# A change to a kernel

A Trainium2 kernel in raw Bass for eight cores. Each change is traced through the code before it is run; then its result is given, and at the end why.

## The inputs

From the reference program:

~~~python
D_MODEL = 2048
BATCH = 32
SEQ = 256
DEPTH = 4
DEC_BATCH = 8
DEC_SEQ = 4096
PAST_LEN = 256
GRID_W = 64
EPS = 1e-6
POOL_W = 512
POOL_WINDOWS = (2, 4, 8, 16)
POOL_GROUPS = len(POOL_WINDOWS)
POOL_GW = POOL_W // POOL_GROUPS
N_HEADS = 8
N_KV = 2
HEAD_DIM = 128
GQA_G = N_HEADS // N_KV
ATTN_W = N_HEADS * HEAD_DIM
KV_W = N_KV * HEAD_DIM
WINDOW = 128
BLOCK = 128
ROPE_BASE = 10000.0
LRU_W = 512
LRU_BLOCKS = 4
LRU_BW = LRU_W // LRU_BLOCKS
CONV_W = 4
CONV_LEFT = 2
LRU_C = 8.0
N_BRANCH = 3
IN_SPLITS = (POOL_W, POOL_W, ATTN_W, KV_W, KV_W, ATTN_W, LRU_W, LRU_W, N_BRANCH * D_MODEL)
IN_W = sum(IN_SPLITS)
IN_OFFSETS = tuple(sum(IN_SPLITS[:i + 1]) for i in range(len(IN_SPLITS) - 1))
kernel_name = 'hybrid_diffusion_prefix_pool_swa_rglru_step'
F32 = jnp.float32
def setup_inputs(seed: int = 0) -> dict:
    key = jax.random.key(seed)
    ks = jax.random.split(key, 24)
    nrm = lambda i, shape, s: jax.random.normal(ks[i], shape, F32) * s
    a0 = jax.random.uniform(ks[19], (DEPTH, 2, LRU_W), F32, 0.9, 0.999)
    return {
        'x_prompt': nrm(0, (BATCH, SEQ, D_MODEL), 1.0),
        'x_sample': nrm(1, (DEC_BATCH, DEC_SEQ, D_MODEL), 1.0),
        'cache_k': nrm(2, (DEC_BATCH, DEPTH, PAST_LEN, N_KV, HEAD_DIM), 1.0),
        'cache_v': nrm(3, (DEC_BATCH, DEPTH, PAST_LEN, N_KV, HEAD_DIM), 1.0),
        'state_lru': nrm(4, (DEC_BATCH, DEPTH, 2, LRU_W), 0.5),
        'c': nrm(5, (DEC_BATCH, D_MODEL), 1.0),
        'c_ctx': nrm(6, (D_MODEL,), 1.0),
        'g_pre': 1.0 + nrm(7, (DEPTH, D_MODEL), 0.02),
        'g_post': 1.0 + nrm(8, (DEPTH, D_MODEL), 0.02),
        'w_ada': nrm(9, (DEPTH, D_MODEL, 3 * D_MODEL), 0.3 * D_MODEL ** -0.5),
        'b_ada': nrm(10, (DEPTH, 3 * D_MODEL), 0.01),
        'w_in': nrm(11, (DEPTH, D_MODEL, IN_W), D_MODEL ** -0.5),
        'w_pool_map': nrm(12, (DEPTH, POOL_GROUPS, POOL_GW, POOL_GW), POOL_GW ** -0.5),
        'pool_scale': 1.0 + nrm(13, (DEPTH, POOL_W), 0.1),
        'attn_sink': nrm(14, (DEPTH, N_HEADS), 0.5),
        'lru_conv_w': nrm(15, (DEPTH, CONV_W, LRU_W), CONV_W ** -0.5),
        'lru_conv_b': nrm(16, (DEPTH, LRU_W), 0.01),
        'lru_gate_w': nrm(17, (DEPTH, 2, 2, LRU_BLOCKS, LRU_BW, LRU_BW), LRU_BW ** -0.5),
        'lru_gate_b': nrm(18, (DEPTH, 2, 2, LRU_W), 0.01),
        'lru_lambda': jnp.log(a0) - jnp.log1p(-a0),
        'w_pool_o': nrm(20, (DEPTH, POOL_W, D_MODEL), POOL_W ** -0.5),
        'w_attn_o': nrm(21, (DEPTH, ATTN_W, D_MODEL), ATTN_W ** -0.5),
        'w_lru_o': nrm(22, (DEPTH, LRU_W, D_MODEL), LRU_W ** -0.5),
        'w_out': nrm(23, (DEPTH, D_MODEL, D_MODEL), D_MODEL ** -0.5),
    }
~~~

## The kernel

This version passes the check below. Parts that the changes do not touch are left out, as marked.

~~~python
import numpy as np
import ml_dtypes
import concourse.bass as bass
import concourse.mybir as mybir
from concourse.bass_utils import run_bass_kernel_spmd
F32 = mybir.dt.float32
BF16 = mybir.dt.bfloat16
ALU = mybir.AluOpType
AF = mybir.ActivationFunctionType
D = 2048
KC = 16
INW = 10752
SEQ = 256
# ... lines 14 to 18 left out
S = 512
# ... lines 20 to 23 left out
class Counts:
# ... lines 25 to 42 left out
    def land(self, name, *events):
        return self._signal(name, 16, events)
# ... lines 45 to 47 left out
    def when(self, *event):
        if not self.final and event not in self.at:
            return self.sem("pe_done"), 1
        name, value = self.at[event]
        return self.sem(name), value
# ... lines 53 to 60 left out
        before, self.empty[b] = self.empty[b], emptied
# ... lines 62 to 65 left out
def carve(tensor, off, shape, dtype):
# ... lines 67 to 73 left out
    elif len(shape) == 3:
        a = a.rearrange("p (a b c) -> p a b c", b=shape[1], c=shape[2])
    return a
def emit(nc, C, final, T, NP, DEPTH):
    assert T % S == 0 and NP % 4 == 0
    C.begin(nc, final)
    tick, land, when = C.tick, C.land, C.when
    TOKS = T + NP * SEQ
    NG = TOKS // S
    NGS = T // S
# ... lines 84 to 89 left out
    xs = din("xs", [T, D])
    xp = din("xp", [NP * SEQ, D])
# ... lines 92 to 106 left out
    ys = dout("ys", [T, D])
    yp = dout("yp", [NP * SEQ, D])
    nk = dout("nk", [NP, DEPTH, SEQ, 256])
    nv = dout("nv", [NP, DEPTH, SEQ, 256])
    nh = dout("nh", [NP, DEPTH, 2, 512])
    xa_s = dscr("xa_s", [T, D])
    xa_p = dscr("xa_p", [NP * SEQ, D])
    hT_d = dscr("hT_d", [2, KC, 128, TOKS], BF16)
    XC_d = dscr("XC_d", [2, 4, 128, TOKS])
    HE_d = dscr("HE_d", [2, 4, 128, TOKS])
    HL_d = dscr("HL_d", [2, 4, 128, TOKS])
    gg_d = dscr("gg_d", [DEPTH, 2, D])
    wb = dscr("wb", [DEPTH, NGRP, 2, 128, 4096], BF16)
    def x_src(l, g):
        t0 = g * S if g < NGS else (g - NGS) * S
        if l == 0:
            tens = xs if g < NGS else xp
        elif (DEPTH - l) % 2 == 0:
# ... lines 125 to 127 left out
        return tens[t0:t0 + S, :]
    def x_dst(l, g):
        t0 = g * S if g < NGS else (g - NGS) * S
# ... lines 131 to 134 left out
        return tens[t0:t0 + S, :]
    def order(l):
        return (list(range(NGS)) if l % 2 == 0 else list(range(NGS))[::-1]) + list(range(NGS, NG))
    class Step:
        def __init__(self, n, l, k, g):
# ... lines 140 to 145 left out
            self.t0 = g * S
            self.so = 0 if self.asc or not self.sample else HALO
            self.base = self.t0 - self.so
            self.lo = max(self.base, 0)
            self.hi = min(self.base + EXT, T) if self.sample else self.t0 + S
# ... lines 151 to 170 left out
        def seq0(self):
            return self.t0 - (3 if self.asc else 2)
        @property
        def conv(self):
            if not self.sample:
                return self.t0, self.t0 + S
            if self.asc:
                return (0 if self.first else self.t0 - 1), (T if self.last else self.t0 + S - 1)
            return (0 if self.last else self.t0 + 2), (T if self.first else self.t0 + S + 2)
# ... lines 180 to 188 left out
    def scans(n):
        out = [("EF"[i], s, s.l + 1, s.d) for i, s in enumerate(e_items(n))]
        if l_item(n):
            out.append(("L", l_item(n), l_item(n).l, l_item(n).d))
        return out
# ... lines 194 to 217 left out
    def slow_sum(n, c):
        jobs = slow_jobs(n)
        return next(((g, i) for i, g in enumerate(jobs) if c == 2 + 4 * i + 4), None)
    def slow_end(n, c):
        jobs = slow_jobs(n)
        return next(((g, i) for i, g in enumerate(jobs) if c == 2 + 4 * i + 5), None)
# ... lines 224 to 232 left out
    KT, V = sb("KT", [2, 1024], BF16), sb("V", [8, 256], BF16)
    U, UL = sb("U", [4, 544]), sb("UL", [4, 520])
    gg, rope = sb("gg", [D]), sb("rope", [2, EXT])
# ... lines 236 to 243 left out
    wg, car = {"E": wgE, "F": wgE, "L": wgL}, {"E": carE, "F": carE, "L": carL}
    way_of = {"E": "E", "F": "E", "L": "L"}
    KTc, Vc, ckb = sb("KTc", [2, 256], BF16), sb("Vc", [2, 256], BF16), sb("ckb", [2, 256], BF16)
    NHs = sb("NHs", [NP * DEPTH * 8])
# ... lines 248 to 252 left out
    K = 1024
# ... lines 254 to 257 left out
    Eb = [at(24 * K + i * K, [512], BF16) for i in range(2)]
    PT = [at(26 * K + i * K, [512], BF16) for i in range(10)]
    HSa, HSb = [at(16 * K, [S]), at(18 * K, [S])], [at(20 * K, [S]), at(22 * K, [S])]
    TA, TB = at(24 * K, [S + 16]), at(24 * K + 2112, [S + 16])
    dB = at(24 * K + 4224, [4, S], BF16)
    SZP = [at(24 * K + 8320 + i * 2 * K, [S]) for i in range(2)]
    sg = [at(i * 2 * K, [S]) for i in range(4)]
    ACC = [at(8 * K + i * 2 * K, [S]) for i in range(2)]
    tm = [at(12 * K + i * 2 * K, [S]) for i in range(2)]
    GX, XCb = at(16 * K, [4, S]), at(24 * K, [2, S], BF16)
    Gr, Gi, Ga = ([at(26 * K + (k * 2 + j) * 2 * K, [S]) for j in range(2)] for k in range(3))
    XCb2 = V[:].rearrange("p a b -> p (a b)")[:, 0:2 * S].rearrange("p (a b) -> p a b", b=S)
    Gr2, Gi2, Ga2 = ([at(4 * K + (k * 2 + j) * 2 * K, [S]) for j in range(2)] for k in range(3))
    def pair_buffers(n, hp):
        return (XCb2, Gr2, Gi2, Ga2) if n < NG and hp else (XCb, Gr, Gi, Ga)
# ... lines 273 to 278 stand in the diff
    Yf = Y[:].rearrange("p a b -> p (a b)").bitcast(F32).rearrange("p (a b) -> p a b", b=D)
    OUT = [Yf[:, i, :] for i in range(2)]
    kvs = [rope[:].rearrange("p a b -> p (a b)")[:, i * 512:(i + 1) * 512] for i in range(2)]
    arow = [at(16 * K + i * 2 * K, [512]) for i in range(2)]
    frow = [UL[:, i, 0:512] for i in range(4)]
    acc = [[UL[:, i * 2 + w, 0:512] for w in range(2)] for i in range(2)]
    brow2, grow2 = rope[:, 0, 0:512], rope[:, 1, 0:512]
    hTf = hT[:].rearrange("p a b -> p (a b)").bitcast(F32)
    xin = [OUT[0], OUT[1], hTf[:, 0:D], hTf[:, D:2 * D]]
    njunk = at(0, [D], BF16)
# ... lines 289 to 294 stand in the diff
    def gbias(l, d, k, n):
        c = 104 + (d * 2 + k) * 4 + n
        return VPT[:, l, c:c + 1]
    def half_in(slot):
        return wr[:, slot, :].rearrange("p (b k c) -> p b k c", b=2, k=KC)
    def prompt_pads(a, width):
        return a.rearrange("p (h c) -> p h c", c=width)
    def blocks(s, qb):
        if not s.sample:
            return [("own", (qb // 2) * 2 + kb, None) for kb in range(2)]
        gq = s.g * 4 + qb
        near = [("own", s.slot((gq + dk) * 128 - s.base), (0, None, 1)[dk + 1])
                for dk in (-1, 0, 1) if 0 <= gq + dk < T // 128]
        return near + [("ctx", cb, None) for cb in range(2)]
    def unit_keys(s, kv, qb):
        n = sum(len(blocks(s, q)) for q in range(qb)) + kv * sum(len(blocks(s, q)) for q in range(4))
        out = []
        for j, (kind, b, mk) in enumerate(blocks(s, qb)):
            k, v = (KT, V) if kind == "own" else (KTc, Vc)
# ... lines 314 to 322 left out
    def masked(s, kv, qb, j):
        n = 0
        for v in range(2):
            for q in range(4):
                for i, (kind, b, mk) in enumerate(blocks(s, q)):
# ... lines 328 to 333 left out
    def pe_program(e):
# ... lines 335 to 345 left out
        def mm(out, pairs, *events):
            last = len(pairs) - 1
            for i, (wt, x) in enumerate(pairs):
# ... lines 349 to 367 left out
        def ada_all(jobs):
            for i, (l, c) in enumerate(jobs):
# ... lines 370 to 412 left out
        def gates(n, X, hp, k, lt):
            if k == 0:
                e.wait_ge(*when("wg", way_of[X], lt))
                e.wait_ge(*when("xcb", n, X, hp))
            for j in range(2):
                p = bank(("g", n, X, hp, k, j), ("g.ev", n, X, hp, k, j))
                mm(p[:], [(wg[X][:, k * 4 + hp * 2 + j, :], pair_buffers(n, hp)[0][:, j, :])], ("g.ps", n, X, hp, k, j))
# ... lines 420 to 438 left out
        def before_main(n, hold):
# ... lines 440 to 443 left out
            for (X, it, lt, d) in scans(n):
                for hp in range(2):
                    for k in range(2):
                        gates(n, X, hp, k, lt)
        def main(n):
# ... lines 449 to 466 left out
            def scores(kv, qb):
                for (st, i) in [(kv, 3)]:
                    e.wait_ge(*when("rp.d" if sample else "rp.q", n, st, i))
                for j, (kT_ap, v_ap, mk, u) in enumerate(unit_keys(s, kv, qb)):
                    p = bank(("s", n, kv, qb, j), ("e", n, kv, qb, j))
                    mm(p[:].rearrange("p (h q) -> p h q", q=128), [(kT_ap, QT[:, :, qb * 128:(qb + 1) * 128])], ("s.ps", n, kv, qb, j))
            def values(kv, qb):
# ... lines 474 to 477 left out
                for j, (kT_ap, v_ap, mk, u) in enumerate(keys):
# ... lines 479 to 484 left out
                for j, (kT_ap, v_ap, mk, u) in enumerate(keys):
# ... lines 486 to 495 left out
            for gi in range(4):
# ... lines 497 to 499 left out
                for i, (a, b) in enumerate(s.ups):
# ... lines 501 to 511 left out
            for kv in range(2):
                for i, (a, b) in enumerate(s.keys):
# ... lines 514 to 520 left out
            for i, (blk, place) in enumerate(s.vblk):
# ... lines 522 to 546 left out
            for c in range(16):
# ... lines 548 to 561 left out
                def gate_pair(k):
                    for (X, it, lt, d) in scans(n):
                        for hp in range(2):
                            if c == G_AT[X] + 2 * hp:
                                gates(n, X, hp, k, lt)
# ... lines 567 to 570 left out
                if c == 0:
# ... lines 572 to 574 left out
                    continue
# ... lines 576 to 623 left out
        e.wait_ge(*when("nh.all"))
        p = bank(("nh",), ("nh.ev",))
        e.transpose(out=p[0:rows, 0:128], in_=NHs[:, 0:rows], identity=ident[:]).then_inc(*tick("pe_done", ("nh.ps",)))
    def act_program(e):
        def act(out, in_, func, *events, **kw):
            e.activation(out=out, in_=in_, func=func, **kw).then_inc(*tick("act_done", *events))
        def ada_rows(jobs):
            for i, (l, c) in enumerate(jobs):
# ... lines 632 to 635 left out
                act(arow[i % 2][0:2, :], banks.of("ada", l, c)[0:2, :], AF.Copy, ("ada.row", l, c))
        def ctx(l):
            e.wait_ge(*when("ctx.ps", l))
            act(KTc[:].rearrange("p a b -> p (a b)"), banks.of("ctx", l)[:].bitcast(BF16)[:, 0:512], AF.Copy, ("ctx.k", l))
        def ul_evict(n, i):
# ... lines 641 to 647 left out
            if s.sample:
                a = s.t0 - s.seq0
                act(UL[:, i, a:a + S], p[:], AF.Copy, ("ul.ev", n, i))
            else:
                act(prompt_pads(UL[:, i, :], 260)[:, :, 2:258], p[:].rearrange("p (h c) -> p h c", c=SEQ), AF.Copy, ("ul.ev", n, i))
        def gates_sigmoid(n, X, hp, s, lt, d):
            _, Gr, Gi, Ga = pair_buffers(n, hp)
            for j in range(2):
                b = hp * 2 + j
                e.wait_ge(*when("g.ps", n, X, hp, 0, j))
                act(Gr[j], banks.of("g", n, X, hp, 0, j)[:], AF.Sigmoid, ("g.ev", n, X, hp, 0, j), bias=gbias(lt, d, 0, b))
            for j in range(2):
                b = hp * 2 + j
                e.wait_ge(*when("g.ps", n, X, hp, 1, j))
                act(Gi[j], banks.of("g", n, X, hp, 1, j)[:], AF.Sigmoid, ("g.ev", n, X, hp, 1, j), bias=gbias(lt, d, 1, b))
        def gates_exp(n, X, hp, s, lt, d):
            _, Gr, Gi, Ga = pair_buffers(n, hp)
            for j in range(2):
                b = hp * 2 + j
                e.wait_ge(*when("g.ev", n, X, hp, 0, j))
                act(Ga[j], Gr[j], AF.Exp, ("ga", n, X, hp, j), scale=spT[:, lt, d * 4 + b:d * 4 + b + 1])
        def gates_cast(n, X, hp, before):
            e.wait_ge(*when("gx.ld", n, X))
# ... lines 671 to 677 stand in the diff
                e.wait_ge(*when("g2", n, X, hp, j))
                act(Gr[j], Gr[j], AF.Sqrt, ("gs", n, X, hp, j), bias=one, scale=-1.0)
        def turn_evict(n, q, l, w):
            for qq in (0, 2):
                e.wait_ge(*when("tr.ps", n, q, qq))
                p = banks.of("tr", n, q, qq)[:]
                p = p if ST[n].l < 0 else p.bitcast(BF16)
                for c4 in range(4):
                    c = qq * 4 + c4
                    act(MG[:, c, q * 128:(q + 1) * 128], p[:, c4 * 128:(c4 + 1) * 128], AF.Identity, ("tr.ev", n, q, qq),
                        scale=Amod[:, l, w, c:c + 1], bias=modT[:, l, c, w:w + 1])
        def turn(n, q):
            s = ST[n]
            if s.l < 0 or s.l + 1 == DEPTH:
                return
            turn_evict(n, q, s.l + 1, s.w)
        def before_main(n):
            s = ST[n]
            for j in range(4):
# ... lines 697 to 700 left out
                act(njunk, xin[j], AF.Square, ("n.ss", n, j), accum_out=ssq[:, col:col + 1], scale=float(D ** -0.5))
# ... lines 702 to 712 left out
            for (X, it, lt, d) in scans(n):
# ... lines 714 to 716 left out
                for hp in range(2):
                    gates_sigmoid(n, X, hp, it, lt, d)
                for hp in range(2):
                    gates_exp(n, X, hp, it, lt, d)
                for hp in range(2):
                    gates_sqrt(n, X, hp)
        def last_pair(n):
            while n >= 0:
                if scans(n):
                    return (n, scans(n)[-1][0], 1)
                n -= 1
            return None
        def main(n):
# ... lines 730 to 732 left out
            def rotated(j):
# ... lines 734 to 738 left out
                for r0 in range(0, 128, 32):
                    act(qsb[j % 2][r0:r0 + 32, 0:b - a], banks.of("rp", n, st, i)[r0 ^ 32:(r0 ^ 32) + 32, 0:b - a], AF.Copy,
                        ("rp.q", n, st, i))
            def plain(st, i, out):
                e.wait_ge(*when("rp.ps", n, st, i))
                act(out, banks.of("rp", n, st, i)[:], AF.Copy, ("rp.q", n, st, i))
            def queries(kv):
                for h in range(4):
                    if sample:
                        rotated(ropes(s).index((kv, h)))
# ... lines 749 to 758 left out
            def exps(kv, qb):
                for j, (kT_ap, v_ap, mk, u) in enumerate(unit_keys(s, kv, qb)):
# ... lines 761 to 771 left out
            def ada_row(al, ac, i):
# ... lines 773 to 777 left out
                act(frow[i % 4][0:2, :], banks.of("ada", al, ac)[0:2, :], AF.Copy, ("ada.row", al, ac))
            e.wait_ge(*when("u.edge", n))
            for gi in range(4):
                for i, (a, b) in enumerate(s.ups):
                    e.wait_ge(*when("up.ps", n, i, gi))
                    p = banks.of("up", n, i, gi)
                    if sample:
                        act(U[:, gi, s.ucol(a):s.ucol(b)], p[:, 0:b - a], AF.Copy, ("up.ev", n, i, gi))
                    else:
                        act(prompt_pads(U[:, gi, :], 272)[:, :, 8:264], p[:].rearrange("p (h c) -> p h c", c=SEQ), AF.Copy,
# ... lines 788 to 794 left out
            if sample:
                e.wait_ge(*when("gx.st", n - 1, "L"))
                for j in range(len(ropes(s)) - 8):
                    rotated(j)
            else:
                for kv in range(2):
                    plain("k", kv, KT[:, kv, 0:S])
            for i, (blk, place) in enumerate(s.vblk):
                e.wait_ge(*when("v.ps", n, i))
                p = banks.of("v", n, i)
                if sample:
                    act(V[:, place, :], p[:, 0:256], AF.Copy, ("v.ev", n, i))
                else:
# ... lines 808 to 810 left out
                    elif k > NGS:
# ... lines 812 to 815 left out
                    act(kvs[i % 2], p[:], AF.Copy, ("v.ev", n, i))
            for gi in range(4):
# ... lines 818 to 820 left out
                elif k or l:
# ... lines 822 to 843 left out
            for c in range(16):
                for b in range(3):
# ... lines 846 to 853 left out
                    for (X, it, lt, d) in scans(n):
                        for hp in range(2):
# ... lines 856 to 858 left out
                            if c == G_AT[X] + 2 * hp and b == 2:
                                gates_sigmoid(n, X, hp, it, lt, d)
                                gates_exp(n, X, hp, it, lt, d)
                            if c == G_AT[X] + 2 * hp + 1 and b == 0:
                                gates_sqrt(n, X, hp)
            def out_evict(q):
                if q >= 2:
                    e.wait_ge(*when("ch.x", n, q - 2))
                for cg in range(4):
                    e.wait_ge(*when("out.ps", n, q, cg))
                    p = banks.of("out", n, q, cg)
                    act(OUT[q % 2][:, cg * 512:(cg + 1) * 512], p[:], AF.Copy, ("out.ev", n, q, cg))
                    if q or cg:
                        e.wait_ge(*when("sq", n, *((q, cg - 1) if cg else (q - 1, 3))))
                    act(junk, p[:], AF.Square, ("sq", n, q, cg), accum_out=ssq[:, q * 4 + cg:q * 4 + cg + 1],
                        scale=float(D ** -0.5))
            def chain(q):
# ... lines 876 to 883 left out
                act(junk2, xio[q % 2], AF.Square, ("ch.q", n, q), accum_out=ssq[:, 20 + q:21 + q], scale=float(D ** -0.5))
                e.wait_ge(*when("ch.q", n, q))
                act(r2, ssq[:, 20 + q:21 + q], AF.Sqrt, ("ch.t", n, q), ("ch.end", n, q), bias=eps)
            for (X, it, lt, d) in scans(n)[-1:]:
# ... lines 888 to 899 left out
        for k in range(DEPTH + 2):
# ... lines 901 to 904 left out
            elif k <= DEPTH:
                act(VPT[:, k - 1, :], p[:, 0:128], AF.Copy, ("vp.ev", k))
            else:
                act(H0T[:], p[:, 0:DEPTH * 8], AF.Copy, ("vp.ev", k))
# ... lines 909 to 922 left out
        e.wait_ge(*when("nh.ps"))
        act(t1[:, 0:128], banks.of("nh")[:, 0:128], AF.Copy, ("nh.ev",))
    def dve_program(e):
        def tt(out, in0, in1, op, *events):
            e.tensor_tensor(out=out, in0=in0, in1=in1, op=op).then_inc(*tick("dve_done", *events))
        def copy(out, in_, *events):
            e.tensor_copy(out=out, in_=in_).then_inc(*tick("dve_done", *events))
        def zero(out, *events):
            e.memset(out, 0.0).then_inc(*tick("dve_done", *events))
        def ada_add(jobs):
            for l, c in jobs:
                e.wait_ge(*when("adat.ps", l, c))
                p = banks.of("adat", l, c)
                for w in range(2):
                    tt(modT[:, l, c * 4:c * 4 + 4, w], p[:, 0:8].rearrange("p (a b) -> p a b", b=2)[:, :, w],
                       VPT[:, l, 32 + c * 4:36 + c * 4], ALU.add, ("ada.ev", l, c))
                if c == 7:
                    e.wait_ge(*when("ada.ev", l, 7))
                    for w in range(2):
                        e.scalar_tensor_tensor(out=Amod[:, l, w, :], in0=modT[:, l, 16:32, w], scalar=1.0,
                                               in1=VPT[:, l, 0:16], op0=ALU.add, op1=ALU.mult).then_inc(
                            *tick("dve_done", ("mod", l)))
        def ada_gate(n, l, c, i):
            e.wait_ge(*when("ada.ps", l, c))
            e.wait_ge(*when("bg.ld", l, c))
# ... lines 948 to 951 left out
            tt(row, banks.of("ada", l, c)[0:2, :], brow2[0:2, :], ALU.add, ("gg.b", l, c))
            e.wait_ge(*when("gg.b", l, c))
            tt(row, row, grow2[0:2, :], ALU.mult, ("gg.row", l, c))
        def slow_products(n, c):
# ... lines 956 to 961 left out
            for k in range(4):
                for w in range(2):
                    kc = h * 4 + k
                    a, f = acc[i][w], cTf[:, kc * 2 + w:kc * 2 + w + 1]
                    if kc:
                        e.wait_ge(*when("slow.k", al, ac, kc - 1, w))
                        e.scalar_tensor_tensor(out=a, in0=w_[:, k, :], scalar=f, in1=a, op0=ALU.mult, op1=ALU.add).then_inc(
# ... lines 969 to 971 left out
        def slow_add(l, c, i):
# ... lines 973 to 976 left out
            e.wait_ge(*when("bg.ld", l, c))
            row = acc[i][0][0:2, :]
            tt(row, banks.of("adat", l, c)[0:2, :], brow2[0:2, :], ALU.add, ("gg.b", l, c))
            e.wait_ge(*when("gg.b", l, c))
            tt(row, row, grow2[0:2, :], ALU.mult, ("gg.row", l, c))
        def ul_save(n):
# ... lines 983 to 989 left out
            copy(ulc[:], UL[:, :, 512:515] if s.asc else UL[:, :, 2:5], ("ul.saved", n))
        def ul_edge(n):
# ... lines 992 to 1004 left out
            elif s.asc:
                copy(UL[:, :, 0:3], ulc[:], ("ul.edge", n))
            else:
                copy(UL[:, :, 514:517], ulc[:], ("ul.edge", n))
# ... lines 1009 to 1012 left out
        def conv(n, b):
# ... lines 1014 to 1022 left out
            else:
                x = lambda j: prompt_pads(UL[:, b, :], 260)[:, :, j:j + SEQ]
                out = xct(n, b)[:, 0:S].rearrange("p (h c) -> p h c", c=SEQ)
            if n >= NG and b >= 2:
                e.wait_ge(*when("xc", n, b - 2))
            elif n < NG and u_item(n - 1):
                e.wait_ge(*when("xc", n - 1, b))
            e.wait_ge(*when("ul.ev", n, b))
            e.tensor_scalar(out=out, in0=x(0), scalar1=cw(l, 0, b), scalar2=VPT[:, l, 100 + b:101 + b], op0=ALU.mult,
                            op1=ALU.add).then_inc(*tick("dve_done", ("cv", n, b, 0)))
            for j in range(1, 4):
                e.wait_ge(*when("cv", n, b, j - 1))
                e.scalar_tensor_tensor(out=out, in0=x(j), scalar=cw(l, j, b), in1=out, op0=ALU.mult, op1=ALU.add).then_inc(
                    *tick("dve_done", ("cv", n, b, j), ("cv.x", n, b)))
        def gates_inputs(n, X, hp):
            _, Gr, Gi, Ga = pair_buffers(n, hp)
            for j in range(2):
# ... lines 1040 to 1046 stand in the diff
            for j in range(2):
                b = hp * 2 + j
                e.wait_ge(*when("gs", n, X, hp, j))
                e.wait_ge(*when("gx", n, X, hp, j))
                tt(Gi[j], Gi[j], Gr[j], ALU.mult, ("gb", n, X, hp, j))
                e.wait_ge(*when("gb", n, X, hp, j))
                if s.sample and s.k:
                    e.wait_ge(*when("car", way_of[X], s.n - 1))
                for h in range(1 if s.sample else 2):
# ... lines 1056 to 1074 stand in the diff
                p = banks.of("tr", n, q, qq)[:]
                p = p if ST[n].l < 0 else p.bitcast(BF16)
                for c4 in range(4):
                    c = qq * 4 + c4
                    e.tensor_scalar(out=MG[:, c, q * 128:(q + 1) * 128], in0=p[:, c4 * 128:(c4 + 1) * 128],
                                    scalar1=Amod[:, l, w, c:c + 1], scalar2=modT[:, l, c, w:w + 1], op0=ALU.mult,
                                    op1=ALU.add).then_inc(*tick("dve_done", ("tr.ev", n, q, qq)))
        def turn(n, q):
            s = ST[n]
            if s.l < 0 or s.l + 1 == DEPTH:
                return
            turn_evict(n, q, s.l + 1, s.w)
        def before_main(n):
            s = ST[n]
            ul_edge(n)
# ... lines 1090 to 1108 left out
            for (X, it, lt, d) in scans(n):
                for hp in range(2):
                    gates_inputs(n, X, hp)
                for hp in range(2):
                    gates_scan(n, X, hp, it, lt, d)
        def last_pair(n):
            while n >= 0:
                if scans(n):
                    return (n, scans(n)[-1][0], 1)
                n -= 1
            return None
        def u_edge(n):
# ... lines 1121 to 1134 left out
            elif s.asc:
                copy(U[:, :, 0:16], U[:, :, 512:528], ("u.edge", n))
            else:
                copy(U[:, :, 512:528], U[:, :, 0:16], ("u.edge", n))
# ... lines 1139 to 1142 left out
        def pool(n):
            s = ST[n]
            own = [(0, 0, S, s.t0 == 0, s.t0 + S == T)] if s.sample else [(0, 0, SEQ, True, True), (272, SEQ, SEQ, True, True)]
# ... lines 1146 to 1151 left out
            for gi in range(4):
# ... lines 1153 to 1155 left out
                for (u0, s0, L, first, last) in own:
# ... lines 1157 to 1161 left out
                    for width, a, b in ((4, TB, TA), (8, TA, TB), (16, TB, TA)):
                        if wv < width:
                            continue
# ... lines 1165 to 1170 left out
                    e.scalar_tensor_tensor(out=dB[:, gi, s0:s0 + L], in0=sums[:, 8:8 + L], scalar=1.0 / wv, in1=u[:, 8:8 + L],
                                           op0=ALU.mult, op1=ALU.subtract).then_inc(*mark(("pool.d", n)))
                    for (flag, which, c0) in ((first, 0, 0), (last, 1, L - 8)):
                        if not flag:
                            continue
                        then()
                        e.tensor_tensor(out=t8[:], in0=sums[:, 8 + c0:16 + c0], in1=edge[:, which, gi * 8:(gi + 1) * 8],
                                        op=ALU.mult).then_inc(*mark())
                        then()
                        e.tensor_tensor(out=dB[:, gi, s0 + c0:s0 + c0 + 8], in0=t8[:], in1=u[:, 8 + c0:16 + c0],
                                        op=ALU.subtract).then_inc(*mark(("pool.d", n)))
        def main(n):
            s = ST[n]
            sample, l, k = s.sample, s.l, s.k
            def rotated(j, outs):
# ... lines 1186 to 1192 left out
                tt(t1[:, 0:m], banks.of("rp", n, st, i)[:, 0:m], rope[:, 0, c:c + m], ALU.mult, ("rp.t1", n, st, i))
                tt(t2[:, 0:m], qsb[j % 2][:, 0:m], rope[:, 1, c:c + m], ALU.mult, ("rp.t2", n, st, i))
                e.wait_ge(*when("rp.t2", n, st, i))
                tt(outs, t1[:, 0:m], t2[:, 0:m], ALU.add, ("rp.n", n, j), ("rp.d", n, st, i))
            def queries(kv):
                j0 = ropes(s).index((kv, 0))
# ... lines 1199 to 1202 left out
            def masks_of(kv, qb):
                for j, (kT_ap, v_ap, mk, u) in enumerate(unit_keys(s, kv, qb)):
                    if mk is None:
                        continue
# ... lines 1207 to 1210 left out
                    tt(PT[u % 10].rearrange("p (h q) -> p h q", q=128), Eb[m % 2].rearrange("p (h q) -> p h q", q=128),
                       masks[:, mk, :].unsqueeze(1).broadcast_to([128, 4, 128]), ALU.mult, ("pt", n, kv, qb, j), ("pt.m", n, m))
            def values(kv, qb):
# ... lines 1214 to 1217 left out
                tt(rec.rearrange("p (h q) -> p h q", q=128), pd[:].rearrange("p (h q) -> p h q", q=128),
# ... lines 1219 to 1223 left out
                tt(rec, po[:], rec, ALU.mult, ("at.o", n, kv, qb))
                e.wait_ge(*when("at.o", n, kv, qb))
                e.wait_ge(*when("za.ev", n, kv, 3))
                tt(Y[:, 4 + kv * 4:8 + kv * 4, qb * 128:(qb + 1) * 128], rec.rearrange("p (h q) -> p h q", q=128),
                   SZ[:, :, qb * 128:(qb + 1) * 128], ALU.mult, ("at.y", n, kv, qb))
            def gated_scan(b):
                e.wait_ge(*when("zl.ev", n, b))
                e.wait_ge(*when("hs.in", n, b))
                tt(HSa[b % 2], HSa[b % 2], HSb[b % 2], ALU.add, ("yl.h", n, b))
                e.wait_ge(*when("yl.h", n, b))
                tt(Y[:, 12 + b, :], SZL[b % 2], HSa[b % 2], ALU.mult, ("yl", n, b))
# ... lines 1235 to 1239 left out
                        if kv:
                            gated_scan(qb - 1)
                values(kv, 3)
                if kv:
                    gated_scan(3)
            u_edge(n)
            ul_edge(n)
            turn(n - 1, 2)
            turn(n - 1, 3)
            e.wait_ge(*when("sc", *last_pair(n - 1), 1))
            if n > NG:
                e.wait_ge(*when("ch.end", n - 1, 3))
                if ST[n - 1].l + 1 < DEPTH:
                    e.wait_ge(*when("tr.ps", n - 1, 3, 3))
            pool(n)
            if sample:
                e.wait_ge(*when("rope", n))
                e.wait_ge(*when("gx.st", n - 1, "L"))
                for j in range(len(ropes(s)) - 8):
                    st, i = ropes(s)[j]
                    a, b = s.keys[i % len(s.keys)]
                    c = s.slot(a) * 128
                    rotated(j, KT[:, i // len(s.keys), c:c + b - a])
            else:
                for i in range(4):
                    e.wait_ge(*when("v.ev", n, i))
                    copy(V[:, i, :], kvs[i % 2][:, 256:512], ("v.cast", n, i))
            if n > NG:
                e.wait_ge(*when("ch.x", n - 1, 3))
            for gi in range(4):
                e.wait_ge(*when("zp.ev", n, gi))
                e.wait_ge(*when("map.ps", n, gi))
                e.scalar_tensor_tensor(out=Y[:, gi, :], in0=banks.of("map", n, gi)[:], scalar=VPT[:, l, 80 + gi:81 + gi],
                                       in1=SZP[gi % 2], op0=ALU.mult, op1=ALU.mult).then_inc(*tick("dve_done", ("map.ev", n, gi)))
# ... lines 1274 to 1285 left out
            for c in range(16):
                for b in range(3):
# ... lines 1288 to 1290 left out
                    if b == 0:
                        if c >= 2:
                            e.wait_ge(*when("mg", n, c - 2))
                        tt(ACC[c % 2], p[:], sg[(c * 3 + b) % 4], ALU.mult, ("mix", n, c, b))
# ... lines 1295 to 1300 left out
                    else:
                        if m >= 2:
                            e.wait_ge(*when("tm", n, m - 2))
                        tt(tm[m % 2], p[:], sg[(c * 3 + b) % 4], ALU.mult, ("mix", n, c, b))
                        e.wait_ge(*when("mix", n, c, b))
                        if b == 1:
                            tt(ACC[c % 2], ACC[c % 2], tm[m % 2], ALU.add, ("tm", n, m))
                        else:
                            e.wait_ge(*when("tm", n, m - 1))
                            tt(MG[:, c, :], ACC[c % 2], tm[m % 2], ALU.add, ("tm", n, m), ("mg", n, c))
                        m += 1
                    for (X, it, lt, d) in scans(n):
                        for hp in range(2):
                            if c == G_AT[X] + 2 * hp and b == 2:
                                gates_inputs(n, X, hp)
                            if c == G_AT[X] + 2 * hp + 1 and b == 1:
                                gates_scan(n, X, hp, it, lt, d)
# ... lines 1318 to 1328 left out
            def chain(q):
# ... lines 1330 to 1338 left out
                e.scalar_tensor_tensor(out=ot, in0=ot, scalar=r1, in1=gg[:], op0=ALU.mult, op1=ALU.mult).then_inc(
# ... lines 1340 to 1342 left out
                tt(xi, xi, ot, ALU.add, ("ch.x", n, q))
# ... lines 1344 to 1364 left out
        copy(ident_b[:], ident[:], ("const.d",))
# ... lines 1366 to 1380 left out
    def pool_program(e):
        todo = []
        def cast(n=1):
            for l, i in todo[:n]:
                e.dma_start(out=wb[l, i].rearrange("h p c -> (h p) c"), in_=w_all[l, i].rearrange("h p c -> (h p) c")).then_inc(
                    *land("cast%d_%d" % (i, l % 2), ("cast", l, i)))
            del todo[:n]
        def gate_load(l, c, before):
# ... lines 1389 to 1392 left out
            e.dma_start(out=brow2[0:2, :], in_=flat[64 * 128 + o:64 * 128 + o + 512].partition_broadcast(2)).then_inc(*land("bg_in"))
            e.dma_start(out=grow2[0:2, :], in_=flat[16 * 128 + o:16 * 128 + o + 512].partition_broadcast(2)).then_inc(
                *land("bg_in", ("bg.ld", l, c)))
        def gate_store(n, l, c):
            e.wait_ge(*when("gg.row", l, c))
            o = (c - 8) * 512
            e.dma_start(out=gg_d[l, :, o:o + 512], in_=frow[ada_jobs(n).index((l, c)) % 4][0:2, :]).then_inc(
                *land("gg_st", ("gg.st", l, c)))
        def gain_load(n):
# ... lines 1402 to 1404 left out
            e.dma_start(out=gg[:], in_=gg_d[s.l, s.w].partition_broadcast(128)).then_inc(*land("gg_in", ("gg", s.l, s.w)))
        def slow_load(n):
            for i, (l, c) in enumerate(slow_jobs(n)):
                if c < 8:
                    continue
# ... lines 1410 to 1416 left out
                e.dma_start(out=brow2[0:2, :], in_=flat[64 * 128 + o:64 * 128 + o + 512].partition_broadcast(2)).then_inc(*land("bg_in"))
                e.dma_start(out=grow2[0:2, :], in_=flat[16 * 128 + o:16 * 128 + o + 512].partition_broadcast(2)).then_inc(
                    *land("bg_in", ("bg.ld", l, c)))
        def slow_store(n):
            for i, (l, c) in enumerate(slow_jobs(n)):
                if c >= 8:
                    e.wait_ge(*when("gg.row", l, c))
                    o = (c - 8) * 512
                    e.dma_start(out=gg_d[l, :, o:o + 512], in_=acc[i][0][0:2, :]).then_inc(*land("gg_st", ("gg.st", l, c)))
        def hT_store(n):
            if u_item(n) is None:
                return
            s = u_item(n)
            e.wait_ge(*when("tr.ev", n - 1, 3, 2))
            e.wait_ge(*when("tr.ev", n - 1, 3, 3))
            e.dma_start(out=hT_d[(s.l + 1) % 2, :, :, s.t0:s.t0 + S].rearrange("c p t -> p c t"), in_=MG[:]).then_inc(
                *land("hT_st", ("hT", n - 1)))
        def conv_store(n):
            s = u_item(n)
            if s is None:
                return
            a, z = s.conv
            for b in range(4):
                e.wait_ge(*when("cv.x", n, b))
                e.dma_start(out=XC_d[(s.l + 1) % 2, b, :, a:z], in_=xct(n, b)[:, 0:z - a]).then_inc(
# ... lines 1442 to 1468 stand in the diff
                    continue
                if any((X, m) for m in range(n) if [1 for (Y_, _, _, _) in scans(m) if Y_ == X]):
                    e.wait_ge(*when("g.ps", n - 1, X, 1, 1, 1))
                e.dma_start(out=wg[X][:].rearrange("p a b -> p (a b)"), in_=w_gate[lt, d]).then_inc(
                    *land("wg_in" + X, ("wg", X, lt)))
        def ctx_keys(l):
            if l:
                e.wait_ge(*when("ctx.ps", l - 1))
            e.dma_start(out=ckb[:], in_=ck[l].rearrange("(b p) c -> p b c", p=128)).then_inc(*land("ckb", ("ckb", l)))
        def ctx_values(l, wait):
            if wait:
                e.wait_ge(*when(*wait))
# ... lines 1481 to 1495 stand in the diff
            if k in (0, NGS):
                if n > NG:
                    e.wait_ge(*when("ch.o", n - 1, 3))
            if k == 0:
                if n > NG:
                    e.wait_ge(*when("map.ps", n - 1, 3))
                e.dma_start(out=wmap_s[:].rearrange("p a b -> p (a b)"), in_=w_map[l]).then_inc(*land("wmap", ("wmap", l)))
            if k in (0, NGS) and n > NG:
                gain_load(n)
            if n > NG:
                hT_store(n)
            else:
                left = len(todo) - len(casts(0))
                cast(left - 9)
# ... lines 1510 to 1516 left out
            if not s.sample:
                for i in range(4):
                    p, r0 = (g - NGS) * 2 + i // 2, (i % 2) * 128
                    e.wait_ge(*when("v.ev", n, i))
                    e.dma_start(out=nk[p, l, r0:r0 + 128, :], in_=kvs[i % 2][:, 0:256]).then_inc(*land("kv_st%d" % (i % 2)))
                    e.dma_start(out=nv[p, l, r0:r0 + 128, :], in_=kvs[i % 2][:, 256:512]).then_inc(
                        *land("kv_st%d" % (i % 2), ("kv.st", n, i)))
            if s.sample:
                e.wait_ge(*when("rp.d", n, 1, 3))
            else:
                e.wait_ge(*when("gx.st", n - 1, "L"))
            for b in range(4):
                if b >= 2:
                    e.wait_ge(*when("yl", n, b - 2))
                if b == 0:
                    e.wait_ge(*when("H", "E", l, g))
                    e.wait_ge(*when("H", "L", l, g))
                e.dma_start(out=HSa[b % 2], in_=HE_d[l % 2, b, :, s.t0:s.t0 + S]).then_inc(*land("hs_in%d" % (b % 2)))
                e.dma_start(out=HSb[b % 2], in_=HL_d[l % 2, b, :, s.t0:s.t0 + S]).then_inc(*land("hs_in%d" % (b % 2), ("hs.in", n, b)))
# ... lines 1536 to 1540 left out
            for (X, it, lt, d) in scans(n):
                scan_load(n, X, it, lt)
# ... lines 1543 to 1551 left out
                scan_store(n, X, it, lt)
# ... lines 1553 to 1555 left out
            if not any(X == "E" for (X, it, lt, d) in scans(n)):
# ... lines 1557 to 1560 left out
            for q in range(4):
                e.wait_ge(*when("ch.x", n, q))
                e.dma_start(out=x_dst(l, g)[q * 128:(q + 1) * 128, :], in_=xio[q % 2]).then_inc(*land("x_st%d" % (q % 2), ("x", n, q)))
                if q < 2:
                    x_load(n, q + 2)
        def x_load(n, q):
# ... lines 1567 to 1575 left out
            e.dma_start(out=xio[q % 2], in_=x_src(s.l, s.g)[q * 128:(q + 1) * 128, :]).then_inc(
                *land("xio%d" % (q % 2), ("x.in", n, q)))
# ... lines 1578 to 1592 left out
    def sp_program(e):
        sent = [0]
        known = set()
        def half(view, dtype=BF16):
# ... lines 1597 to 1601 left out
            e.dma_start(out=out if dtype == BF16 else out.bitcast(F32), in_=view).then_inc(
                *land("wr_full%d" % (n % NHALF), ("w.full", n)))
# ... lines 1604 to 1612 left out
        def step_load(n):
            if n >= N:
                return
            s = ST[n]
            if s.sample:
                if n > NG:
                    for (al, ac) in slow_jobs(n - 1) + ada_jobs(n - 1):
                        if ac >= 8:
                            e.wait_ge(*when("gg.row", al, ac))
                    p = ST[n - 1]
                    if p.sample:
                        e.wait_ge(*when("rp.d", n - 1, 1, 3))
                    else:
                        e.wait_ge(*when("v.cast", n - 1, 3))
                        for i in (2, 3):
                            e.wait_ge(*when("kv.st", n - 1, i))
                a = s.base + HALO
# ... lines 1630 to 1635 stand in the diff
                        in_=hT_d[s.l % 2, :, :, s.lo:s.hi].rearrange("c p t -> p c t")).then_inc(*land("hT_in", ("hT.in", n)))
        def before_main(n):
            s = ST[n]
            for j in range(4):
                if n:
                    e.wait_ge(*when("tr.ps", n - 1, j, 3))
                e.dma_start(out=xin[j], in_=x_src(0, s.g)[j * 128:(j + 1) * 128, :]).then_inc(*land("xin%d" % j, ("xin", n, j)))
            if n == 1:
                group(0, G_UL)
        def main(n):
            s = ST[n]
            for i in range(5):
                group(s.l, i)
            if u_item(n):
                group(u_item(n).l + 1, G_UL)
            for i in range(6, NGRP):
# ... lines 1652 to 1654 left out
                if slow_at(n, i - 9):
                    (al, ac), h, _ = slow_at(n, i - 9)
# ... lines 1657 to 1659 left out
        e.dma_start(out=ident[:], in_=c_ident).then_inc(*land("const"))
        e.dma_start(out=masks[:], in_=c_mask.rearrange("m p c -> p m c")).then_inc(*land("const"))
        e.dma_start(out=edge[:].rearrange("p a b -> p (a b)"), in_=c_edge.rearrange("a b -> (a b)").partition_broadcast(128)
                    ).then_inc(*land("const", ("const",)))
        for k in range(DEPTH + 2):
            rows, src = (32, c2) if k == 0 else ((DEPTH * 8, st_in) if k == DEPTH + 1 else (128, vp[k - 1]))
            e.dma_start(out=vpin[k][0:rows, :], in_=src).then_inc(*land("vpin%d" % k, ("vpin", k)))
            if k == 0:
                ada(0, 0)
        for l in range(DEPTH):
            e.dma_start(out=tmpa[:, l, 8:16], in_=sink[l].partition_broadcast(128)).then_inc(*land("sink", ("sink",)))
# ... lines 1671 to 1679 left out
        e.wait_ge(*when("nh.ev"))
        e.dma_start(out=nh.rearrange("p l d (n c) -> (p l d n) c", c=128), in_=t1[0:NP * DEPTH * 8, 0:128]).then_inc(*land("nh_st"))
# ... lines 1682 to 1695 left out
def _consts(T):
# ... lines 1697 to 1718 left out
    for gi, w in enumerate(POOL_W):
# ... lines 1720 to 1727 left out
def pack_all(inputs, f):
# ... lines 1729 to 1731 left out
    def block(w, c):
        return w[:, :, c:c + 128].reshape(n, KC, 128, 128).transpose(0, 2, 1, 3).reshape(n, 128, D)
    out = np.empty((n, NGRP, 2, 128, 4096), np.float32)
    for i in range(25):
        if i < 9:
            b = [block(w_in, GROUPS[i] + j * 128) for j in range(4)]
        else:
            c = (i - 9) * 128
            b = [block(w_in, C_MG + j * D + c) for j in range(3)] + [block(w_br, c)]
        for j in range(4):
            out[:, i, j // 2, :, (j % 2) * D:(j % 2 + 1) * D] = b[j]
# ... lines 1743 to 1747 left out
def run(inputs, T, NP, DEPTH, n_cores):
# ... lines 1749 to 1771 left out
    for b in range(n_cores):
        c2 = np.stack([c_[b].reshape(16, 128), cctx.reshape(16, 128)], axis=1).reshape(32, 128)
        m = dict(shared)
        m.update({
            "xs": xs_[b], "xp": np.ascontiguousarray(xp_[b * NP:(b + 1) * NP].reshape(NP * SEQ, D)),
# ... lines 1777 to 1783 left out
    y_p = np.concatenate([R[b]["yp"].reshape(NP, SEQ, D) for b in range(n_cores)], axis=0)
    y_s = np.stack([R[b]["ys"] for b in range(n_cores)], axis=0)
    n_k = np.concatenate([R[b]["nk"].reshape(NP, DEPTH, SEQ, 2, 128) for b in range(n_cores)], axis=0)
    n_v = np.concatenate([R[b]["nv"].reshape(NP, DEPTH, SEQ, 2, 128) for b in range(n_cores)], axis=0)
    n_h = np.concatenate([R[b]["nh"].reshape(NP, DEPTH, 2, 512) for b in range(n_cores)], axis=0)
# ... lines 1789 to 1792 left out
~~~

## The check

Each version is built for the chip and then run in the instruction-level simulator with its race detector on. The run must end, and the outputs must be finite and agree with the reference within bounds. A version can fail by a data race, a semaphore race, a deadlock, NaN or inf, wrong values, a read of memory that it has not written, or a refusal by the build. The simulator fills memory that was never written with NaN and refuses most reads of bytes that still belong to an earlier tile.

## Change 1, to the kernel above

~~~diff
--- before.py
+++ after.py
@@ -273,6 +273,8 @@
     XCt = [at(32 * K + i * 2080, [520]) for i in range(2)]
     def xct(n, b):
         return U[:, b, 0:520] if n < NG else XCt[b % 2]
+    def ahead():
+        return [(n, X) for n in range(NG) for (X, _, _, _) in scans(n)]
     xio = [at(i * 8 * K, [D]) for i in range(2)]
     XN = [at(24 * K + i * 4 * K, [D], BF16) for i in range(2)]
     junk, junk2 = at(32 * K, [512], BF16), at(33 * K, [D], BF16)
@@ -289,6 +291,12 @@
     vpin = [at(k * 512, [128]) for k in range(DEPTH + 2)]
     tmpa, tmpb = at(4 * K, [4, 16]), at(5 * K, [4, 8])
     t8, ulc, sel = sb("t8", [8]), sb("ulc", [4, 3]), sb("sel", [3])
+    KTf = KT[:].rearrange("p a b -> p (a b)").bitcast(F32)
+    GX2 = [KTf.rearrange("p (a b) -> p a b", b=S), hTf[:, 2 * D:2 * D + 2 * S].rearrange("p (a b) -> p a b", b=S)]
+    def gx(n, X, hp):
+        if n < NG and (len(ahead()) - 1 - ahead().index((n, X))) % 2:
+            return GX2[hp]
+        return GX[:, hp * 2:hp * 2 + 2, :]
     eps, one = small[:, 0:1], small[:, 2:3]
     def cw(l, j, n):
         return VPT[:, l, 84 + j * 4 + n: 85 + j * 4 + n]
@@ -671,7 +679,7 @@
             if before:
                 e.wait_ge(*when("sc", *before, 1))
                 e.wait_ge(*when("gs", *before, 1))
-            act(pair_buffers(n, hp)[0], GX[:, hp * 2:hp * 2 + 2, :], AF.Copy, ("xcb", n, X, hp))
+            act(pair_buffers(n, hp)[0], gx(n, X, hp), AF.Copy, ("xcb", n, X, hp))
         def gates_sqrt(n, X, hp):
             _, Gr, Gi, Ga = pair_buffers(n, hp)
             for j in range(2):
@@ -1040,7 +1048,7 @@
                 e.wait_ge(*when("ga", n, X, hp, j))
                 tt(Gr[j], Ga[j], Ga[j], ALU.mult, ("g2", n, X, hp, j))
                 e.wait_ge(*when("xcb", n, X, hp))
-                tt(Gi[j], Gi[j], GX[:, hp * 2 + j, :], ALU.mult, ("gx", n, X, hp, j))
+                tt(Gi[j], Gi[j], gx(n, X, hp)[:, j, :], ALU.mult, ("gx", n, X, hp, j))
         def gates_scan(n, X, hp, s, lt, d):
             _, Gr, Gi, Ga = pair_buffers(n, hp)
             way = slice(None, None, -1) if d else slice(None)
@@ -1056,19 +1064,20 @@
                     a, z = (0, S) if s.sample else (h * SEQ, h * SEQ + SEQ)
                     c0 = (lt * 2 + d) * 4 + b
                     init = 0.0 if not s.sample else (car[X][:, b:b + 1] if s.k else H0T[:, c0:c0 + 1])
-                    e.tensor_tensor_scan(out=GX[:, b, a:z][:, way], data0=Ga[j][:, a:z][:, way], data1=Gi[j][:, a:z][:, way],
+                    e.tensor_tensor_scan(out=gx(n, X, hp)[:, j, a:z][:, way], data0=Ga[j][:, a:z][:, way], data1=Gi[j][:, a:z][:, way],
                                          initial=init, op0=ALU.mult, op1=ALU.add).then_inc(*tick("dve_done", ("sc", n, X, hp, j)))
             if hp == 0:
                 return
             e.wait_ge(*when("sc", n, X, 1, 1))
-            if s.sample:
-                c = 0 if d else S - 1
-                copy(car[X][:], GX[:, :, c], ("car", way_of[X], s.n), ("gx.cp", n, X))
-            else:
+            for hh in range(2):
+                if s.sample:
+                    c = 0 if d else S - 1
+                    copy(car[X][:, hh * 2:hh * 2 + 2], gx(n, X, hh)[:, :, c], ("car", way_of[X], s.n), ("gx.cp", n, X))
+                    continue
                 for h in range(2):
                     p = (s.g - NGS) * 2 + h
-                    c0 = ((p * DEPTH + lt) * 2 + d) * 4
-                    copy(NHs[:, c0:c0 + 4], GX[:, :, h * SEQ + (0 if d else SEQ - 1)], ("gx.cp", n, X), ("nh.all",))
+                    c0 = ((p * DEPTH + lt) * 2 + d) * 4 + hh * 2
+                    copy(NHs[:, c0:c0 + 2], gx(n, X, hh)[:, :, h * SEQ + (0 if d else SEQ - 1)], ("gx.cp", n, X), ("nh.all",))
         def turn_evict(n, q, l, w):
             for qq in (1, 3):
                 e.wait_ge(*when("tr.ps", n, q, qq))
@@ -1442,27 +1451,31 @@
                     *land("xc_st%d" % b, ("xc", n, b)))
         def scan_load(n, X, s, lt):
             names = [Y_ for (Y_, _, _, _) in scans(n)]
-            if names.index(X):
+            if n < NG:
+                i = ahead().index((n, X))
+                if i >= 2:
+                    e.wait_ge(*when("gx.st", *ahead()[i - 2]))
+            elif names.index(X):
                 e.wait_ge(*when("gx.st", n, names[names.index(X) - 1]))
-            elif n >= NG:
+            else:
                 e.wait_ge(*when("yl", n, 3))
                 if u_item(n):
                     for b in range(4):
                         e.wait_ge(*when("xc", n, b))
-            elif scans(n - 1):
-                e.wait_ge(*when("gx.st", n - 1, scans(n - 1)[-1][0]))
             if X != "L":
                 for m in (s.n + 1, s.n + 2):
                     if u_item(m):
                         for b in range(4):
                             e.wait_ge(*when("xc", m, b))
-            e.dma_start(out=GX[:], in_=XC_d[lt % 2, :, :, s.t0:s.t0 + S].rearrange("n p t -> p n t")).then_inc(
-                *land("gx_in", ("gx.ld", n, X)))
+            for hp in range(2):
+                e.dma_start(out=gx(n, X, hp), in_=XC_d[lt % 2, hp * 2:hp * 2 + 2, :, s.t0:s.t0 + S].rearrange("n p t -> p n t")
+                            ).then_inc(*land("gx_in%d" % (n < NG and ahead().index((n, X)) % 2), ("gx.ld", n, X)))
         def scan_store(n, X, s, lt):
             e.wait_ge(*when("gx.cp", n, X))
             to = HL_d if X == "L" else HE_d
-            e.dma_start(out=to[lt % 2, :, :, s.t0:s.t0 + S].rearrange("n p t -> p n t"), in_=GX[:]).then_inc(
-                *land("gx_st", ("gx.st", n, X), ("H", way_of[X], lt, s.g)))
+            for hp in range(2):
+                e.dma_start(out=to[lt % 2, hp * 2:hp * 2 + 2, :, s.t0:s.t0 + S].rearrange("n p t -> p n t"), in_=gx(n, X, hp)
+                            ).then_inc(*land("gx_st", ("gx.st", n, X), ("H", way_of[X], lt, s.g)))
         def gate_weights(n):
             for (X, s, lt, d) in scans(n):
                 if X == "F" or (n and (X, lt) in [(Y_, l_) for (Y_, _, l_, _) in scans(n - 1)]):
@@ -1481,15 +1494,18 @@
             e.dma_start(out=Vc[:], in_=cv[l].rearrange("(b p) c -> p b c", p=128)).then_inc(*land("Vc", ("ctx.v", l)))
         def before_main(n):
             gate_weights(n)
-            for (X, s, l, d) in scans(n)[:1]:
-                scan_load(n, X, s, l)
             hT_store(n + 1)
             conv_store(n)
             cast(1)
-            for i, (X, s, l, d) in enumerate(scans(n)):
-                if i:
-                    scan_load(n, X, s, l)
-                scan_store(n, X, s, l)
+            coming = [(n, i) for i in range(1, len(scans(n)))] + ([(n + 1, 0)] if n + 1 < NG and scans(n + 1) else [])
+            for i in range(max(len(scans(n)), len(coming))):
+                if i < len(coming):
+                    m, j = coming[i]
+                    Y_, t_, lt_, _ = scans(m)[j]
+                    scan_load(m, Y_, t_, lt_)
+                if i < len(scans(n)):
+                    X, s, l, d = scans(n)[i]
+                    scan_store(n, X, s, l)
         def main(n):
             s = ST[n]
             l, k, g = s.l, s.k, s.g
@@ -1630,6 +1646,8 @@
                 e.dma_start(out=rope[:, 0, :], in_=c_cos[:, a:a + EXT]).then_inc(*land("rope_in"))
                 e.dma_start(out=rope[:, 1, :], in_=c_sin[:, a:a + EXT]).then_inc(*land("rope_in", ("rope", n)))
             e.wait_ge(*(when("ml.ps", n - 1, 15, 2) if n > NG else when("tr.ps", n - 1, 3, 3)))
+            if n == NG:
+                e.wait_ge(*when("gx.st", *ahead()[-2]))
             for g in sorted({s.lo // S, (s.hi - 1) // S}):
                 e.wait_ge(*when("hT", ST_at(s.l - 1, g)))
             e.dma_start(out=hT[:, :, s.lo - s.base:s.hi - s.base],
~~~

### Trace

1. The hunks, in order.
- `ahead()`: the list of (n, X) scans of steps n < NG.
- `GX2`, `gx()`: a second scan buffer, half in `KT` (bitcast fp32), half in `hTf[:, 2*D:2*D+2*S]`, chosen by parity counted from the end of `ahead()`.
- `gates_cast`, `gates_inputs`, `gates_scan`: `GX` slices become `gx(n, X, hp)`.
- The carry and `NHs` copies split into two halves `hh`, with the events `car`, `gx.cp`, `nh.all` named on each.
- `scan_load`: for n < NG it waits on `gx.st` of scan i−2; two DMAs; semaphore `gx_in0` or `gx_in1`.
- `scan_store`: two DMAs, both on the one semaphore `gx_st`.
- Pool `before_main`: the load of the next scan is issued before the store of the current one.
- `step_load`: at n == NG a wait on `gx.st` of `ahead()[-2]`.

2. Shapes. T = 4096, NP = 4, TOKS = 5120, NG = 10, NGS = 8. `KT` is [2, 1024] bf16, 4096 bytes, so 1024 fp32, which is [2, 512]: it fits exactly. The `hTf` slice is fp32 elements 4096 to 5120, bytes 16 to 20 KiB, past `xin[3] = hTf[:, D:2*D]`, which ends at 4096. `hT` holds KC chunks of `EXT` bf16 columns; its size line is left out, and 20 KiB needs EXT ≥ 640. Both halves lie in SBUF, fp32, aligned, legal for ScalarE, VectorE and a GpSimd DMA. Nothing new is allocated.

3. Buffer parity against semaphore parity. With M = len(ahead()), scan i uses `GX2` when M−1−i is odd: scan M−1 uses `GX`, scan M−2 uses `GX2`. The semaphore is picked by `index % 2`. Both alternate with i, so scans i and i+2 share a buffer and a load semaphore. For n ≥ NG, `"%d" % False` gives `gx_in0`.

4. Is the first scan still loaded? The removed `scans(n)[:1]` load is replaced by `(n + 1, 0)` in `coming`. Only a scan at n = 0 would lose its load. `group(0, G_UL)` is fetched at n == 1, and `scan_load` waits on `xc` of steps s.n+1 and s.n+2, so the first scan falls later than step 0. The bodies of `e_items` and `l_item` are left out.

5. Can the earlier load deadlock? Load (n+1, 0) now sits in Pool `before_main(n)`, after `conv_store(n)`. An "L" scan waits on no `xc`. An "E" scan at step n+1 waits on `xc` of s.n+1 and s.n+2; these are met only if s.n+2 ≤ n. The lag is in left-out lines, so no finding rests on it. `gate_weights(n+1)` is issued after the stores of step n, and its only wait, where its conditions let it have one, is on `g.ps` of step n, which needs only loads already issued.

6. Load semaphores. Load i adds 16 twice to `gx_in(i%2)`; a consumer waits for the total after both DMAs, taking the last registration of `gx.ld` as the value. Could load i+2 fill that count? It waits on `gx.st` of scan i, which follows `gx.cp` of scan i, which follows `gx.ld` of scan i. It cannot be in flight with load i. The first main load on `gx_in0` follows `yl` of step NG and comes after scan M−1 has been computed, since Pool's last store waited on its `gx.cp`.

7. The store semaphore, run by hand. Pool issues, for one scan per step: load 0; load 1, store 0; load 2, store 1; load 3, store 2. Store i adds 16 twice, so `gx.st` of scan i is `gx_st` ≥ 32(i+1): 32, 64, 96. Load 2 has `e.wait_ge(*when("gx.st", *ahead()[i - 2]))`, so Pool waits for 32 before load 2 and therefore before store 1. Load 3 waits for 64 before store 2. In a middle trip, load i+1 waits for store i−1 and precedes store i. With two scans in a step, `coming` = [(n,1), (n+1,0)]: load, store, load, store, the same chain. Through store M−2 only one store pair is ever in flight.

8. The last trip, n = NG−1 = 9. `n + 1 < NG` is false, so `coming` holds only (9, i) for i ≥ 1. Whatever the number of scans in the step, the final loop trip has `i == len(coming)` and issues no load. So store M−1 has no load in front of it, and load M, which would have waited for store M−2, does not exist. The only wait in `scan_store` is `gx.cp` of scan M−1. Its chain: load M−1 waited on store M−3 only, and the compute of scan M−1 follows the compute of scan M−2 on VectorE, not its store. In the passing code the removed waits (`names.index(X) - 1`, `scans(n - 1)[-1]`) put each load behind the previous store, so every store pair was complete before the next started. That order is gone for this pair. If the two scans straddle steps 8 and 9, `hT_store(10)`, `conv_store(9)` and `cast(1)` lie between them, and their printed waits name `tr.ev` and `cv.x`, not `gx.st`. Stores M−2 and M−1, four DMAs, can be in flight together on `gx_st`.

9. Who waits on the middle value? The new line in `step_load`: `if n == NG: e.wait_ge(*when("gx.st", *ahead()[-2]))`, that is `gx_st` ≥ 32(M−1). The Trainium skill, "DMA: Bandwidth & Descriptors", says that when DMAs in flight share a semaphore, the later one's early engine completions can fill the count before the earlier one has landed, and that DMAs of one queue are not ordered. So increments of store M−1 can meet a wait meant for store M−2. The lines before that wait (`rope` loads, `tr.ps` of step 9) do not order SP against store M−1. The wait on `("H", "E", l, g)` in Pool `main` can carry the same value. The wait is ambiguous by construction, on every schedule.

10. What follows it. The `hT` load at n = NG overwrites bytes 16 to 20 KiB, which store M−2 reads as `GX2[1]`. With the ambiguous wait that write after read is not soundly ordered: a data race, but one met only behind the wait.

11. `KT` reuse. In main step NG, VectorE writes `KT` in `rotated` after `e.wait_ge(*when("gx.st", n - 1, "L"))`. "L" is last in `scans(9)`, so it is scan M−1, value 32M, the total of all stores: that wait covers store M−2 as well. `GX` overlaps `HSa`, `HSb`, and those loads come after `rp.d`, behind the same wait.

12. The split copies. `car[X][:, 0:2]` and `[:, 2:4]` take columns S−1 or 0 of each half; `NHs` offsets become c0 and c0+2, the same four columns as before. The wait on `("sc", n, X, 1, 1)` counts `dve_done` past the hp = 0 scans too. `gx.cp` takes its last tick, after both halves. Values are unchanged.

13. Weighing. Shapes, space and values hold, and the load semaphores are sound. The missing wait before store M−1 leaves two store pairs on `gx_st` while SP waits on the middle count; this is met at the turn from step 9 to step 10, ahead of the `hT` overwrite that depends on it. A deadlock from the earlier "E" load would come sooner but rests on unseen lines. The forecast is a semaphore race on `gx_st`.

Verdict before the run: it fails with a semaphore race (chance of passing: 17 in 100).

### Result

The version failed with a semaphore race.

~~~text
SemaphoreRace: Pool (I-155269) increments semaphore 132:gx_st from 256 to 272 and is not ordered after SP (I-158250)'s wait for it >= 256, which can be met by Pool (I-155266) (incremented it to 240), Pool (I-155267) (incremented it to 256) and also by Pool (I-155267) (incremented it to 256) and this update: on hardware the wait may pass after either.
~~~

## Trying a fix

Steps 8 and 9 found it. SP's wait for 256 is `when("gx.st", *ahead()[-2])`, so M = 9; 240 and 256 are store M−2's increments, and 272 is store M−1's first. Store M−1 must wait for store M−2, as KT's reuse needs their single total.

~~~diff
--- before.py
+++ after.py
@@ -1473,4 +1473,6 @@
         def scan_store(n, X, s, lt):
             e.wait_ge(*when("gx.cp", n, X))
+            if n < NG and ahead().index((n, X)):
+                e.wait_ge(*when("gx.st", *ahead()[ahead().index((n, X)) - 1]))
             to = HL_d if X == "L" else HE_d
             for hp in range(2):
~~~

Every store before step NG now follows its predecessor's full count, so 272 comes after the increments that 256 counted. Earlier stores already had this order through the loads, and the loads stay ahead of the stores. No count changes, and Pool waits only for a store it has issued, so no deadlock is added. The remaining risk is a fault hidden after the turn to step NG, in the `hT` or `KT` reuse or a left-out line. Chance of passing: 83 in 100.

The patched version passed the check.

The run confirms in the simulator that ordering the last two store pairs closes the race and adds no deadlock; the patched version was not run on a chip. The patch cures the fault: the early loads stay, and only the overlap of those two stores is given up. The cause's "must wait" is too strong: a store semaphore per buffer, with a wait on `ahead()[-2]` before `KT` is rewritten, could also serve.

## Why change 1 failed

The Trainium skill, "DMA: Bandwidth & Descriptors", gives the rule: DMAs in flight on one semaphore can fill each other's count. A later increment is safe if it is ordered after the wait, or after the increments counted. Before the change, each load's wait on the previous store gave that order for the stores before step NG.

A chip could be harmed: the wait may pass early, and the `hT` load could then overwrite `GX2[1]` while the store still reads it.

The trace in hindsight. Steps 8 and 9 decided it, and what they find holds; only step 8's "store pair" is wrong for the passing code, where each store was one DMA.

The message supports step 6's assumption that an event takes its last registration: the count that SP waits for is reached by the second DMA of a store. The patched version keeps the early loads, so the doubts of steps 4 and 5 (lost first load, deadlock) close in the simulator. Steps 2 (`EXT`), 4, 5 and 11 (`l_item` at step 9) rested on left-out lines; no message tested step 9's remark on `("H", "E", l, g)`. At step NG Pool reaches that wait only after `rp.d`, behind VectorE's wait for the total of step 11, so all the stores have landed by then and that wait cannot pass early. Step 10's `hT` overwrite is ordered in the patched version. Step 11's cover of `KT` rests on both stores counting on one semaphore, which the patch keeps.

To carry over. When a change double-buffers a tile and lets loads run ahead of stores, check whether two stores can be in flight on one semaphore while some engine waits on the count between them. Run the last trip by hand, where the prefetch that carried the ordering wait drops out.
